# A change to a kernel

A Trainium2 kernel in Tile. Each change is traced through the code before it is run; then its result is given, and at the end why.

## The inputs

From the reference program:

~~~python
D_MODEL = 1024
BATCH = 1
SEQ = 2048
DEPTH = 1
N_MIXERS = 3
NORM_EPS = 1e-6
RW_HEAD = 64
RW_HEADS = D_MODEL // RW_HEAD
RW_WIDTH = RW_HEADS * RW_HEAD
RW_DECAY_RANK = 64
RW_AAA_RANK = 64
RW_VRES_RANK = 32
RW_GN_EPS = 64e-5
SSD_EXPAND = 2
SSD_WIDTH = SSD_EXPAND * D_MODEL
SSD_HEAD = 64
SSD_HEADS = SSD_WIDTH // SSD_HEAD
SSD_GROUPS = 8
SSD_STATE = 128
SSD_CONV = 4
SSD_CHUNK = 128
SSD_CONV_DIM = SSD_WIDTH + 2 * SSD_GROUPS * SSD_STATE
SB_HEAD = 64
SB_HEADS = D_MODEL // SB_HEAD
SB_WIDTH = SB_HEADS * SB_HEAD
SB_BLOCK = 128
SB_SCALE = 1.0 / math.sqrt(SB_HEAD)
kernel_name = "hybrid_rwkv7_ssd_stickbreak_trunk"
_drawn_inputs = setup_inputs
def setup_inputs(seed: int = 0) -> dict:
    key = jax.random.key(seed)
    kx, k0, k1, k2, k3 = jax.random.split(key, 5)
    inputs = {"x": jax.random.normal(kx, (BATCH, SEQ, D_MODEL), jnp.float32)}
    inputs.update(_rwkv_params(k0, "l0_", value_residual=False))
    inputs.update(_mamba2_params(k1, "l1_"))
    inputs.update(_stickbreak_params(k2, "l2_"))
    inputs.update(_rwkv_params(k3, "l3_", value_residual=True))
    return inputs
def setup_inputs(seed=0):
    import zlib
    import numpy as np
    out = dict(_drawn_inputs(seed))
    spreads = {}
    factors = {'l0_w_up': 5.356, 'l0_k_k': 2.77, 'l0_gn_w': 2.712, 'l0_gn_b': 8.0}
    for name, (base, spread) in spreads.items():
        noise = np.random.default_rng([zlib.crc32(name.encode()), seed]).standard_normal(out[name].shape)
        drawn = base * np.exp(spread * noise) if base else spread * noise
        out[name] = __import__('jax').numpy.asarray(drawn.astype(out[name].dtype))
    for name, factor in factors.items():
        out[name] = (out[name] * factor).astype(out[name].dtype)
    return out
~~~

## The kernel

This version passes the check below. Parts that the changes do not touch are left out, as marked.

~~~python
import math
from collections import deque
from contextlib import ExitStack
import concourse.bass as bass
import concourse.tile as tile
from concourse import mybir
F32 = mybir.dt.float32
F32R = mybir.dt.float32r
I32 = mybir.dt.int32
BF16 = mybir.dt.bfloat16
AF = mybir.ActivationFunctionType
ALU = mybir.AluOpType
AX = mybir.AxisListType
PSUM = bass.MemoryType.PSUM
DRAM = bass.MemoryType.DRAM
P = 128
D = 1024
NCT = D // P
HEADS = 16
N = 64
NP = 8
L = 32
TB = 256
NC = TB // L
NORM_EPS = 1e-6
GN_EPS = 64e-5
PARAMS = ("norm", "mu_r", "mu_w", "mu_k", "mu_v", "mu_a", "mu_g", "w0", "a0", "k_k", "k_a", "r_k", "gn_b")
PI = {n: i for i, n in enumerate(PARAMS)}
def rwkv7_kernel(ctx, tc, a, T):
    nc = tc.nc
    NB = T // TB
    NT = T // P
# ... lines 33 to 39 stand in the diff
        if op1 is None:
            nc.vector.tensor_scalar(out=out, in0=in0, scalar1=s1, scalar2=None, op0=op0)
        else:
            nc.vector.tensor_scalar(out=out, in0=in0, scalar1=s1, scalar2=s2, op0=op0, op1=op1)
    def act(out, in_, f, **k):
        nc.scalar.activation(out, in_, f, **k)
    cpool = ctx.enter_context(tc.tile_pool(name="cpool", bufs=1))
    dram = ctx.enter_context(tc.tile_pool(name="dram", bufs=1, space=DRAM))
# ... lines 48 to 51 left out
    mask = consts[:, 256:320]
    hsel = consts[:, 320:384].rearrange("p (i c) -> p i c", i=2)
    prm = cpool.tile([P, len(PARAMS), NCT], F32, name="prm")
    nc.sync.dma_start(prm, a["params"])
    def pr(n, i):
        return prm[:, PI[n], i : i + 1]
    dprm = cpool.tile([P, 4, NCT], F32, name="dprm")
    ts(dprm[:, 0], prm[:, PI["w0"]], 0.5, None, mul)
    ts(dprm[:, 1], prm[:, PI["a0"]], 0.5, None, mul)
    ts(dprm[:, 2], prm[:, PI["k_a"]], 0.5, None, mul)
    ts(dprm[:, 3], prm[:, PI["k_a"]], -0.5, 1.0, mul, add)
    rstd = cpool.tile([P, NT], F32, name="rstd")
    v_d = dram.tile([T, D], F32, name="v_d")
    vc_d = dram.tile([T, D], F32, name="vc_d")
    g_d = [dram.tile([P, NCT, TB], F32, name=f"g_d{b}") for b in range(NB)]
    lo_d = [dram.tile([P, TB], F32, name=f"lo_d{b}") for b in range(NB)]
    mk_d = [dram.tile([NCT, P, TB], F32, name=f"mk_d{b}") for b in range(NB)]
    mr_d = [dram.tile([NCT, P, TB], F32, name=f"mr_d{b}") for b in range(NB)]
    bn_d = [dram.tile([2, P, HEADS], F32, name=f"bn_d{b}") for b in range(NB)]
    pl_d = [dram.tile([P, NC, NP], F32, name=f"pl_d{b}") for b in range(NB)]
    ra_d = [dram.tile([NC // 2, P, NP, 2, 64], F32, name=f"ra_d{b}") for b in range(NB)]
    bk_d = [dram.tile([NC // 2, P, NP, 2, 64], F32, name=f"bk_d{b}") for b in range(NB)]
    def split(hi, lo, x):
        nc.scalar.copy(hi, x)
        tt(lo, x, hi.bitcast(F32), sub)
    def rsqrt(pool, out, x, shape, nm):
        y = pool.tile(shape, F32, name=nm + "y", tag="rq", bufs=4)
        t = pool.tile(shape, F32, name=nm + "t", tag="rq", bufs=4)
        h = pool.tile(shape, F32, name=nm + "h", tag="rq", bufs=4)
        ts(y.bitcast(I32), x.bitcast(I32), -0.5, 1597463007.0, mul, add)
        ts(h, x, -0.5, None, mul)
        for it in range(3):
# ... lines 84 to 96 stand in the diff
                    s = t2.tile([P, 512], F32, name=f"{nm}s{ct}{q}", tag="t2")
                    nc.sync.dma_start(s, src[ct * P : (ct + 1) * P, sl])
                    nc.scalar.copy(hi[ct][:, sl], s)
                    tt(lo[ct][:, sl], s, hi[ct][:, sl].bitcast(F32), sub)
            return hi, lo
        bcs = [None]
        def make_bc(b, nm):
            ps = ops.tile([P, TB], F32, name=f"bcp{nm}{b}", tag="bcp")
            for q in range(2):
                dg = hp.tile([P, P], F32, name=f"dg{nm}{b}{q}", tag="dg")
                ts(dg, ident, rstd[:, 2 * b + q : 2 * b + q + 1], None, mul)
                nc.tensor.matmul(ps[:, q * P : (q + 1) * P], ones, dg, start=True, stop=True)
            bc = hp.tile([P, TB + 1], F32, name=f"bc{nm}{b}", tag="bc")
            nc.scalar.copy(bc[:, 1:], ps)
            if b == 0:
                nc.gpsimd.memset(bc[:, 0:1], 0.0)
            else:
                nc.scalar.copy(bc[:, 0:1], bcs[0][:, TB : TB + 1])
            bcs[0] = bc
            return bc
        def make_h(b, ct, bc, nm):
            x = hp.tile([P, TB + 1], F32, name=f"x{nm}{b}{ct}", tag="x")
# ... lines 119 to 123 left out
            h = hp.tile([P, TB + 1], F32, name=f"h{nm}{b}{ct}", tag="h")
# ... lines 125 to 137 left out
        def load_mix(src, nm, b):
            hi, lo = mix_tiles(nm, b)
# ... lines 140 to 145 left out
        with ExitStack() as pa:
            hp = pa.enter_context(tc.tile_pool(name="hp", bufs=2))
            ops = pa.enter_context(tc.tile_pool(name="ops", bufs=1, space=PSUM))
            sp = pa.enter_context(tc.tile_pool(name="sp", bufs=2))
            cp = pa.enter_context(tc.tile_pool(name="cp", bufs=1))
            pps = pa.enter_context(tc.tile_pool(name="pps", bufs=3, space=PSUM))
            wl = cp.tile([P, NCT, P], F32, name="wl")
# ... lines 153 to 157 left out
            wv = wg = None
            for b in range(NB):
                ms = cp.tile([P, 2], F32, name=f"ms{b}", tag="ms")
                for q in range(2):
                    xn = sp.tile([P, D], F32, name=f"xn{b}{q}", tag="xn", bufs=1)
                    nc.scalar.dma_start(xn, a["x"][(2 * b + q) * P : (2 * b + q + 1) * P, :])
                    jk = sp.tile([P, D], BF16, name=f"jk{b}{q}", tag="jk", bufs=1)
                    act(jk, xn, AF.Square, accum_out=ms[:, q : q + 1])
                ms2 = cp.tile([P, 2], F32, name=f"msb{b}", tag="ms2")
                ts(ms2, ms, 1.0 / D, NORM_EPS, mul, add)
# ... lines 168 to 171 left out
                lps = pps.tile([P, TB], F32, name=f"lps{b}", tag="lps", bufs=1)
                for ct in range(NCT):
                    h, dx, xt = make_h(b, ct, bc, "a")
                    nc.tensor.matmul(lps, wl[:, ct], h, start=(ct == 0), stop=False)
                    nc.tensor.matmul(lps, mwl[:, ct], dx, start=False, stop=(ct == NCT - 1))
                    stt(xt, dx, pr("mu_v", ct), h, mul, add)
                    split(mvh[ct], mvl[ct], xt)
                    for nm, dst in (("k", mk_d), ("r", mr_d)):
                        mo = hp.tile([P, TB], F32, name=f"mo{nm}{b}{ct}", tag="mo")
                        stt(mo, dx, pr("mu_" + nm, ct), h, mul, add)
                        nc.sync.dma_start(dst[b][ct], mo)
                    stt(dx, dx, pr("mu_g", ct), h, mul, add)
                    split(mgh[ct], mgl[ct], dx)
                lo = sp.tile([P, TB], F32, name=f"lo{b}", tag="lo")
                act(lo[0:64], lps[0:64], AF.Tanh)
# ... lines 187 to 194 stand in the diff
                        ps = pps.tile([P, 512], F32, name=f"vps{b}{q}{n}", tag="vg")
                        proj(ps, lambda c: mvh[c][:, q * P : (q + 1) * P], lambda c: mvl[c][:, q * P : (q + 1) * P],
                             lambda c: wv[0][c][:, ns], lambda c: wv[1][c][:, ns])
                        vo = t2.tile([P, 8, N], F32, name=f"vo{b}{q}{n}", tag="t2")
                        nc.scalar.copy(vo, ps.rearrange("p (h n) -> p h n", n=N))
                        nc.sync.dma_start(v_d[rows, ns].rearrange("t (h n) -> t h n", n=N), vo)
                        mn = sp.tile([P, 8], F32, name=f"mn{b}{q}{n}", tag="mn")
                        nc.vector.tensor_reduce(mn, vo, AX.X, add)
                        ts(mn, mn, 1.0 / N, None, mul)
                        vc = t2.tile([P, 8, N], F32, name=f"vc{b}{q}{n}", tag="t2")
# ... lines 205 to 211 stand in the diff
                    sl = slice(i * P, (i + 1) * P)
                    proj(ps, lambda c: wg[0][c][:, sl], lambda c: wg[1][c][:, sl], lambda c: mgh[c], lambda c: mgl[c])
                    go = sp.tile([P, TB], F32, name=f"go{b}{i}", tag="go")
                    act(go, ps, AF.Tanh, scale=0.5)
                    stt(go, go, 1.0, ps, add, mul)
                    nc.sync.dma_start(g_d[b][:, 4 * (i % 2) + i // 2], go)
        with ExitStack() as pb:
            def pool(n, bufs, **k):
                return pb.enter_context(tc.tile_pool(name=n, bufs=bufs, reuse_waits="tile", **k))
            tp, kp, sm = pool("tp", 5), pool("kp", 10), pool("sm", 1)
            kps, aps_ = pool("kps", 3, space=PSUM), pool("aps", 1, space=PSUM)
            uph = sm.tile([P, D], F32R, name="uph")
            upl = sm.tile([P, D], F32R, name="upl")
            selb = sm.tile([80, NP * P], BF16, name="selb")
            for q in range(2):
                qs = slice(q * 512, (q + 1) * 512)
# ... lines 228 to 230 left out
                s = t2.tile([P, 512], F32, name=f"sels{q}", tag="t2")
                nc.scalar.dma_start(s[0:80], a["sel"][:, qs])
                nc.scalar.copy(selb[:, qs], s[0:80])
            rmask = sm.tile([P, NC, L], BF16, name="rmask")
            nc.gpsimd.memset(rmask, 1.0)
            nc.gpsimd.memset(rmask[:, :, 0:1], 0.0)
            rsT = sm.tile([80, TB], BF16, name="rsT")
            nc.gpsimd.memset(rsT, 0.0)
# ... lines 239 to 250 stand in the diff
                proj(ps, lambda c: wk[0][c][:, sl], lambda c: wk[1][c][:, sl], lambda c: mh[c], lambda c: ml[c])
                k = kp.tile([P, TB], F32, name=f"k{b}{p}", tag="k")
                nc.scalar.copy(k, ps)
                sq = tp.tile([P, TB], F32, name=f"sq{b}{p}", tag="sq", bufs=2)
                act(sq, ps, AF.Square, scale=pr("k_k", p))
                ks[b, p], sqs[b, p] = k, sq
            def sums(dst, src, b, p0):
                for p in range(p0, p0 + 2):
                    i, j = divmod(p, 4)
                    nc.tensor.matmul(dst[32 * j : 32 * j + 32], hsel[:, i], src.pop((b, p)), start=(i == 0), stop=(i == 1),
                                     tile_position=(0, 32 * j))
            def tokenmajor(src, b, nm):
                c = tp.tile([P, TB], F32, name=f"{nm}c{b}", tag="t")
                nc.scalar.copy(c, src)
                tr = aps_.tile([P, 2, 4, 32], F32, name=f"{nm}t{b}", tag="rb")
                for q in range(2):
                    nc.tensor.transpose(tr[:, q].rearrange("p j x -> p (j x)"), c[:, q * P : (q + 1) * P], ident)
                return tr[:, :, :, 0:4]
            def rs_a(b):
                tr = tokenmajor(st.pop(("ss", b)), b, "ss")
                ss = sm.tile([P, 2, 16], F32, name=f"ss{b}", tag="ss")
                ts(ss.rearrange("p q (j x) -> p q j x", x=4), tr, 1e-24, None, ALU.max)
                rs = sm.tile([P, 2, 16], F32, name=f"rsk{b}", tag="rsk")
                rsqrt(sm, rs, ss, [P, 2, 16], f"rk{b}")
                st["rs", b] = rs
            def rs_b(b):
                rs = st.pop(("rs", b))
                tr = aps_.tile([P, TB], F32, name=f"rtp{b}", tag="rb")
                for q in range(2):
                    nc.tensor.transpose(tr[0:16, q * P : (q + 1) * P], rs[:, q], ident)
                r1 = sm.tile([16, TB], F32, name=f"r1{b}", tag="r1")
                r2 = sm.tile([16, TB], BF16, name=f"r2{b}", tag="r2")
                nc.scalar.copy(rsT[0:16], tr[0:16])
                tt(r1, tr[0:16], rsT[0:16], sub)
                nc.scalar.copy(r2, r1)
                nc.scalar.copy(rsT[32:48], r2)
                tt(rsT[64:80], r1, r2, sub)
            def bn_out(b):
                tr = tokenmajor(st.pop(("bn", b)), b, "bn")
                bn = sm.tile([P, 2, HEADS], F32, name=f"bn{b}", tag="bn")
                for h in range(2):
                    nc.vector.tensor_copy(bn[:, :, 8 * h : 8 * h + 8].rearrange("p q (i j) -> p q i j", j=4),
                                          tr.rearrange("p q j (i h) -> p q h i j", h=2)[:, :, h])
                nc.sync.dma_start(bn_d[b].rearrange("q p h -> p q h"), bn)
            def load_lo(b):
# ... lines 296 to 298 left out
                xl = sm.tile([P, TB], F32R, name=f"xl{b}", tag="xl")
                split(xh, xl, s)
                st["lo", b] = xh, xl
                st["pl", b] = sm.tile([P, NC, NP], F32, name=f"plast{b}", tag="plast", bufs=2)
                st["bn", b] = aps_.tile([P, TB], F32, name=f"bnp{b}", tag="bnp")
            def chain_a(b, p):
                sl = slice(p * P, (p + 1) * P)
                xh, xl = st["lo", b]
# ... lines 307 to 319 stand in the diff
                act(ei, th, AF.Exp, scale=-1.0)
                e = tp.tile([P, NC, L + 1], F32, name=f"e{b}{p}", tag="e", bufs=1)
                nc.gpsimd.memset(e[:, :, 0:1], 1.0)
# ... lines 323 to 329 stand in the diff
                us[b, p] = u
                st["ch"] = th, ei, e, ta
            def chain_b(b, p):
                th, ei, e, ta = st["ch"]
                u, k = us[b, p], ks.pop((b, p))
                sl = slice(p * P, (p + 1) * P)
                rb = aps_.tile([P, TB], F32, name=f"rb{b}{p}", tag="rb")
                nc.tensor.matmul(rb, selb[:, sl], rsT, start=True, stop=True)
                kn = th
                stt(kn, k, pr("k_k", p), rb, mul, mul)
                ra = t2.tile([P, NC, 64], F32, name=f"ra{b}{p}", tag="t2")
                bk = t2.tile([P, NC, 64], F32, name=f"bk{b}{p}", tag="t2")
                ko = 0 if p < 4 else L
                tt(ra[:, :, L:], c3(kn), e[:, :, 0:L], mul)
                stt(bk[:, :, L - ko : 2 * L - ko], c3(kn), -0.5, c3(ta), mul, mul)
                tt(u, k, u, mul)
                tt(bk[:, :, ko : ko + L], c3(u), c3(ei), mul)
                mh, ml = st["mr", b]
# ... lines 348 to 356 stand in the diff
                    if b >= 0:
                        load_lo(b)
                    n = 0
                    def k_next():
                        nonlocal n
# ... lines 362 to 367 stand in the diff
                        if b >= 0:
                            chain_a(b, p)
                        k_next()
                        if p == 0:
                            k_next()
                            if b > 0:
                                sums(st["bn", b - 1], us, b - 1, 6)
                            if b >= 0:
                                rs_b(b)
# ... lines 377 to 383 stand in the diff
                            sums(st["ss", b + 1], sqs, b + 1, p)
                    if b + 1 < NB:
                        st["mr", b + 1] = load_mix(mr_d, "m1", b + 1)
                        rs_a(b + 1)
                    if b >= 0:
                        nc.sync.dma_start(pl_d[b], st["pl", b])
                sums(st["bn", NB - 1], us, NB - 1, 6)
                bn_out(NB - 1)
# ... lines 392 to 401 stand in the diff
            nc.gpsimd.memset(st, 0.0)
# ... lines 403 to 410 stand in the diff
            for ct in range(NCT):
                for q in range(2):
                    qs = slice(q * 512, (q + 1) * 512)
# ... lines 414 to 431 stand in the diff
            bns[g] = s2.tile([P, NC, 4], F32, name=f"bn{g}", tag="bn", bufs=3)
# ... lines 433 to 471 stand in the diff
                    bkt[g, i] = tbp.tile([P, 2, NP, 64], F32, name=f"bt{g}{i}", tag="bt")
                bt = bkt[g, i]
                ps = tps.tile([P, 4, P], F32, name=f"tps{g}{i}{w}", tag="tps")
                for p in range(4):
                    nc.tensor.transpose(ps[:, p], bks[g, i][:, 4 * w + p].rearrange("p c n -> p (c n)"), ident)
                with urgent():
                    for j in range(2):
                        for h in range(2):
# ... lines 480 to 511 stand in the diff
            i, j = divmod(c, 2)
# ... lines 513 to 552 stand in the diff
                        nc.scalar.copy(uv[rb, j, 4 * w : 4 * w + 4], gu[rb, 1])
        def r_d(ch, w):
            g, c, i, j, m, uv, ra = parts(ch)
            bt = bkt[g, i]
            dp = sps.tile([P, 4, N], F32, name=f"dp{ch}_{w}", tag="dp")
            for p in range(4):
                for h in range(2):
                    H = slice(64 * h, 64 * h + 64)
                    nc.tensor.matmul(dp[H, p], bt[H, j, 4 * w + p], uv[H, j, 4 * w + p], start=True, stop=True)
            with urgent():
                tt(S[w], S[w], dp, add)
                return tt(S[w], S[w], pls[g][:, c, 4 * w : 4 * w + 4][:, :, None].broadcast_to([P, 4, N]), mul)
        def r_y(ch):
            g, c, i, j, m, uv, ra = parts(ch)
            y = ybank[:, ch % 2]
            for p in range(4):
# ... lines 569 to 575 stand in the diff
            if c % 4 == 0:
                ys[t] = yp.tile([P, 4, 4, N], F32, name=f"y{t}", tag="y", bufs=2)
            with urgent():
                nc.scalar.copy(ys[t][:, c % 4], y)
        def tail_dve(t):
            y = ys[t]
            def big(nm):
                return yp.tile([P, 2, 4, N], F32, name=f"{nm}{t}", tag="big", bufs=2)
            def sml(nm):
                return yp.tile([P, 4, 4], F32, name=f"{nm}{t}", tag="sml", bufs=3)
            def bc(z):
                return z[:, :, :, None].broadcast_to([P, 2, 4, N])
            bn = bns[t // 2][:, 4 * (t % 2) : 4 * (t % 2) + 4]
            var, rst = sml("var"), sml("rst")
            hs = [slice(0, 2), slice(2, 4)]
            for i, x in enumerate(hs):
                sq = big(f"sq{i}_")
                act(sq, y[:, x], AF.Square)
                nc.vector.tensor_reduce(var[:, x], sq, AX.X, add)
            ts(var, var, 1.0 / N, GN_EPS, mul, add)
            rsqrt(yp, rst, var, [P, 4, 4], f"gr{t}")
            tok = v_d[t * P : (t + 1) * P].rearrange("(c t) (k x) -> t c k x", t=L, k=4)
            for i, x in enumerate(hs):
                v = big(f"v{i}_")
                for k in range(4):
                    nc.sync.dma_start(v[32 * k : 32 * k + 32].rearrange("t c p n -> t c (p n)"), tok[:, x, k])
                tt(y[:, x], y[:, x], bc(rst[:, x]), mul)
                tt(y[:, x], y[:, x], gw[:, None].broadcast_to([P, 2, 4, N]), mul)
                tt(v, v, bc(bn[:, x]), mul)
                tt(y[:, x], y[:, x], v, add)
        def tail_pe(t):
            y = ys.pop(t)
            b, q = t // 2, t % 2
            st = {}
            orow = slice(t * P, (t + 1) * P)
            def tr(k):
# ... lines 612 to 663 stand in the diff
                pro = g + 1 < NB
                if c == 0 and pro:
                    load_g(g + 1)
                    for i in range(4):
                        todo["m", i] = deque()
                        todo["t", i] = deque()
                nslot = 0
                def slot():
# ... lines 672 to 674 left out
                    if pro:
                        for kind, i in plan.get(k, ()):
                            if kind == "m" and not todo["m", i]:
                                load_q(g + 1, i)
                                todo["m", i].extend(prod_m(g + 1, i))
                                todo["t", i].extend(prod_t(g + 1, i))
                            todo[kind, i].popleft()[1]()
                    for k0, t in ((26, 2 * g), (8, 2 * g - 1)):
                        if t >= 0 and k0 <= k < k0 + 2:
                            if k == k0:
                                tails[t] = tail_pe(t)
# ... lines 686 to 692 stand in the diff
                    last = r_d(ch - 1, 1)
                    r_y(ch - 1)
                    if c == 4 and pro:
                        invert(g + 1, last.ins)
                    if c % 4 == 0:
                        tail_dve(ch // 4 - 1)
                    if ch % 2 == 0:
                        if ch // 2 + 1 < NCH // 2:
                            load_v(ch // 2 + 1)
                r_state(ch, 0)
                slot()
                r_u(ch, 0)
                slot()
                r_state(ch, 1)
                r_d(ch, 0)
                slot()
                r_u(ch, 1)
# ... lines 710 to 712 left out
            tail_dve(2 * NB - 1)
            while outs:
                outs.popleft()()
            tr, mm = tail_pe(2 * NB - 1)
            for fn in tr + mm:
                fn()
def layout(inputs, np):
    f = lambda k: np.asarray(inputs[k], dtype=np.float32) if inputs[k].dtype != np.float32 else np.asarray(inputs[k])
    x = f("x")[0]
    T = x.shape[0]
# ... lines 723 to 753 left out
def kernel(**inputs):
# ... lines 755 to 758 left out
    T = arrays["x"].shape[0]
# ... lines 760 to 766 left out
~~~

## The check

Each version is built for the chip and then run in the instruction-level simulator with its race detector on. The run must end, and the outputs must be finite and agree with the reference within bounds. A version can fail by a data race, a semaphore race, a deadlock, NaN or inf, wrong values, a read of memory that it has not written, or a refusal by the build. The simulator fills memory that was never written with NaN and refuses most reads of bytes that still belong to an earlier tile. Tile gives a tile its slot at its first write; tiles of one tag take their slots in the order in which the code first writes them, while other ready work may be reordered; a deadlock over slots is found when the kernel is built.

## Change 1, to the kernel above

~~~diff
--- before.py
+++ after.py
@@ -33,7 +33,7 @@
     NCH = T // L
     mul, add, sub = ALU.mult, ALU.add, ALU.subtract
     def stt(out, in0, s, in1, op0, op1):
-        nc.vector.scalar_tensor_tensor(out=out, in0=in0, scalar=s, in1=in1, op0=op0, op1=op1)
+        return nc.vector.scalar_tensor_tensor(out=out, in0=in0, scalar=s, in1=in1, op0=op0, op1=op1)
     def tt(out, in0, in1, op):
         return nc.vector.tensor_tensor(out=out, in0=in0, in1=in1, op=op)
     def ts(out, in0, s1, s2, op0, op1=None):
@@ -84,13 +84,79 @@
             tt(t, y, y, mul)
             tt(t, t, h, mul)
             stt(y if it < 2 else out, t, 1.5, y, add, mul)
+    ras, bks, ms_, zs, live, new = {}, {}, {}, {}, {}, {}
+    wa = ctx.enter_context(tc.tile_pool(name="wa", bufs=NCT))
+    def slot_a(tag, shape):
+        return lambda nm: wa.tile(shape, F32, name=nm, tag=tag)
+    new["r"] = slot_a("h", [P, NP, 2, 64])
+    new["m"] = slot_a("l", [P, 2, 2, 4, 64])
+    def urgent():
+        return tc.high_priority(offset=100000)
+    def load_q(g, i, what="kr"):
+        for x, t, d in (("k", bks, bk_d), ("r", ras, ra_d)):
+            if x in what:
+                t[g, i] = new[x](f"l{x}{g}{i}")
+                nc.sync.dma_start(t[g, i], d[g][i])
+    def prt(h, w):
+        o = 64 * h + 32 * w
+        return slice(o, o + 32), slice(64 * h + 32 * (1 - w), 64 * h + 32 * (1 - w) + 32)
+    def prod_m(g, i):
+        out = []
+        def mm(j, w):
+            if j == 0 and w == 0:
+                ms_[g, i] = new["m"](f"m{g}{i}")
+                if i == 0 and g:
+                    zs[g] = new["z"](f"z{g}")
+            m = ms_[g, i]
+            if w == 0:
+                live["mps"] = new["mps"](f"mps{g}{i}{j}")
+            ps = live["mps"]
+            for p in range(4):
+                for h in range(2):
+                    H = slice(64 * h, 64 * h + 64)
+                    nc.tensor.matmul(ps[H, w, p], bks[g, i][H, 4 * w + p, j], ras[g, i][H, 4 * w + p, j], start=True, stop=True)
+            if w == 1:
+                with urgent():
+                    tt(m[:, :, j].rearrange("p w x c -> p w x c"), ps, mask[:, None, None, :].broadcast_to([P, 2, 4, 64]), mul)
+                if j == 1:
+                    nd = dram.tile([32, L, L], F32, name=f"nd{g}_{i}")
+                    for h in range(2):
+                        for v in range(2):
+                            o = 16 * h + 8 * v
+                            nc.sync.dma_start(nd[o : o + 8].rearrange("x s t -> s x t"),
+                                              m[prt(h, v)[1], v, :, :, L:].rearrange("s c p t -> s (c p) t"))
+                    nc.sync.dma_start(zs[g][32 * i : 32 * i + 32], nd)
+        for j in range(2):
+            for w in range(2):
+                out.append((0.65, lambda j=j, w=w: mm(j, w)))
+        return out
+    def invert(g, after=None):
+        z = zs.pop(g)
+        with tc.issue_after(after) if after is not None else ExitStack():
+            substitute(g, z)
+        qd = dram.tile([P, L, L], F32, name=f"qd{g}")
+        nc.sync.dma_start(qd, z)
+        for i in range(4):
+            for h in range(2):
+                for w in range(2):
+                    o = 32 * i + 16 * h + 8 * w
+                    nc.sync.dma_start(ms_[g, i][prt(h, w)[1], w, :, :, L:].rearrange("s c p t -> s (c p) t"),
+                                      qd[o : o + 8].rearrange("x s t -> s x t"))
+    def substitute(g, z):
+        for j in range(L - 2, 0, -1):
+            w = L - 1 - j
+            tm = new["tm"](f"tm{g}{j}")
+            t3 = tm[:, 0 : j * w].rearrange("p (s t) -> p s t", t=w)
+            tt(t3, z[:, 0:j, j : j + 1].broadcast_to([P, j, w]), z[:, j : j + 1, j + 1 :].broadcast_to([P, j, w]), mul)
+            tt(z[:, 0:j, j + 1 :], z[:, 0:j, j + 1 :], t3, add)
+        nc.vector.memset(z.rearrange("p s t -> p (s t)")[:, 0 : L * L : L + 1], 1.0)
     with ExitStack() as p0:
-        wpool = p0.enter_context(tc.tile_pool(name="wpool", bufs=16))
+        wb = p0.enter_context(tc.tile_pool(name="wb", bufs=NCT))
         mix = p0.enter_context(tc.tile_pool(name="mix", bufs=NCT))
         t2 = p0.enter_context(tc.tile_pool(name="t2", bufs=4))
-        def load_w(src, nm):
-            hi = [wpool.tile([P, D], F32R, name=f"{nm}h{ct}", tag="wh") for ct in range(NCT)]
-            lo = [wpool.tile([P, D], F32R, name=f"{nm}l{ct}", tag="wl") for ct in range(NCT)]
+        def load_w(src, nm, pool):
+            hi = [pool.tile([P, D], F32R, name=f"{nm}h{ct}", tag="h") for ct in range(NCT)]
+            lo = [pool.tile([P, D], F32R, name=f"{nm}l{ct}", tag="l") for ct in range(NCT)]
             for q in range(2):
                 sl = slice(q * 512, (q + 1) * 512)
                 for ct in range(NCT):
@@ -187,8 +253,8 @@
                 nc.scalar.copy(lo[64:128], lps[64:128])
                 nc.sync.dma_start(lo_d[b], lo)
                 if wv is None:
-                    wv = load_w(a["w_v"], "wv")
-                    wg = load_w(a["w_g"], "wg")
+                    wv = load_w(a["w_v"], "wv", wa)
+                    wg = load_w(a["w_g"], "wg", wb)
                 for n in range(2):
                     for q in range(2):
                         rows, ns = slice((2 * b + q) * P, (2 * b + q + 1) * P), slice(n * 512, (n + 1) * 512)
@@ -205,7 +271,7 @@
                         tt(vc, vo, mn[:, :, None].broadcast_to([P, 8, N]), sub)
                         nc.sync.dma_start(vc_d[rows, ns].rearrange("t (h n) -> t h n", n=N), vc)
                 if b == NB - 1:
-                    wk = load_w(a["w_k"], "wk")
+                    wk = load_w(a["w_k"], "wk", wa)
                     mk = load_mix(mk_d, "m0", 0)
                 for i in range(NCT):
                     ps = pps.tile([P, TB], F32, name=f"gps{b}{i}", tag="vg")
@@ -239,12 +305,12 @@
             C = -0.5 * math.exp(-0.5)
             cb = sm.tile([P, 1], F32, name="cb")
             nc.gpsimd.memset(cb, C)
-            wr = load_w(a["w_r"], "wr")
+            wr = load_w(a["w_r"], "wr", wb)
             c3 = lambda z: z.rearrange("p (c l) -> p c l", l=L)
             ks, sqs, us, st = {}, {}, {}, {}
             def k_proj(b, p):
                 if p == 0:
-                    st["ss", b] = aps_.tile([P, TB], F32, name=f"ssp{b}", tag="ssp")
+                    st["ss", b] = aps_.tile([P, 2, TB], F32, name=f"ssp{b}", tag="ssp")[:, 0]
                 sl = slice(p * P, (p + 1) * P)
                 mh, ml = st["mk", b]
                 ps = kps.tile([P, TB], F32, name=f"kps{b}{p}", tag="kr")
@@ -307,13 +373,13 @@
                 plast = st["pl", b]
                 def t_(nm):
                     return tp.tile([P, TB], F32, name=f"{nm}{b}{p}", tag="t")
-                wa = [aps_.tile([P, TB], F32, name=f"wa{j}_{b}{p}", tag=f"wa{j}") for j in range(2)]
+                wup = [aps_.tile([P, TB], F32, name=f"wa{j}_{b}{p}", tag=f"wa{j}") for j in range(2)]
                 for k, (l, r) in enumerate(((uph, xh), (uph, xl), (upl, xh))):
                     for j in range(2):
                         H = slice(64 * j, 64 * j + 64)
-                        nc.tensor.matmul(wa[j], l[H, sl], r[H], start=(k == 0), stop=(k == 2))
+                        nc.tensor.matmul(wup[j], l[H, sl], r[H], start=(k == 0), stop=(k == 2))
                 th = t_("th")
-                act(th, wa[0], AF.Tanh, scale=0.5, bias=dprm[:, 0, p : p + 1])
+                act(th, wup[0], AF.Tanh, scale=0.5, bias=dprm[:, 0, p : p + 1])
                 act(th, th, AF.Identity, scale=C, bias=cb)
                 nc.vector.tensor_tensor_scan(th, rmask.rearrange("p c l -> p (c l)"), th, 0.0, mul, add)
                 ei = t_("ei")
@@ -323,7 +389,7 @@
                 act(e[:, :, 1:], c3(th), AF.Exp)
                 nc.gpsimd.tensor_copy(plast[:, :, p], e[:, :, L])
                 ta = t_("ta")
-                act(ta, wa[1], AF.Tanh, scale=0.5, bias=dprm[:, 1, p : p + 1])
+                act(ta, wup[1], AF.Tanh, scale=0.5, bias=dprm[:, 1, p : p + 1])
                 u = tp.tile([P, TB], F32, name=f"u{b}{p}", tag="u", bufs=3)
                 act(u, ta, AF.Identity, scale=dprm[:, 2, p : p + 1], bias=dprm[:, 3, p : p + 1])
                 stt(ta, ta, 1.0, ei, add, mul)
@@ -348,9 +414,13 @@
                 ps = kps.tile([P, TB], F32, name=f"rps{b}{p}", tag="kr")
                 proj(ps, lambda c: wr[0][c][:, sl], lambda c: wr[1][c][:, sl], lambda c: mh[c], lambda c: ml[c])
                 tt(ra[:, :, 0:L], c3(ps), e[:, :, 1:], mul)
-                stt(u, ps, pr("r_k", p), u, mul, mul)
+                last = stt(u, ps, pr("r_k", p), u, mul, mul)
                 for z, d in ((ra, ra_d), (bk, bk_d)):
                     nc.sync.dma_start(d[b][:, :, p].rearrange("i p c l -> p i c l"), z.rearrange("p (i c) l -> p i c l", c=2))
+                return last
+            new["k"] = slot_a("h", [P, NP, 2, 64])
+            new["z"] = slot_a("l", [P, L, L])
+            new["mps"] = lambda nm: aps_.tile([P, 2, 4, 64], F32, name=nm, tag="ssp")
             with tc.manual_schedule(engines={mybir.EngineType.PE}):
                 st["mk", 0] = mk
                 for b in range(-1, NB):
@@ -362,6 +432,13 @@
                         if b + 1 < NB and n < NP:
                             k_proj(b + 1, n)
                             n += 1
+                    if b == NB - 1:
+                        for what in "kr":
+                            for i in range(4):
+                                load_q(0, i, what)
+                        zs[0] = new["z"]("z0")
+                        tm0 = wa.tile([P, D], F32, name="tm0", tag="l")
+                        new["tm"] = lambda nm: tm0
                     for p in range(NP):
                         if p == NP - 1 and b + 2 < NB:
                             st["mk", b + 2] = load_mix(mk_d, "m0", b + 2)
@@ -377,7 +454,12 @@
                         if p == 1 and b > 0:
                             bn_out(b - 1)
                         if b >= 0:
-                            chain_b(b, p)
+                            last = chain_b(b, p)
+                        if b == NB - 1 and 1 <= p <= 4:
+                            for _, fn in prod_m(0, p - 1):
+                                fn()
+                        if b == NB - 1 and p == 6:
+                            invert(0, last.ins)
                         if p % 2 == 0 and p and b >= 0:
                             sums(st["bn", b], us, b, p - 2)
                         if p % 2 == 0 and b + 1 < NB:
@@ -392,10 +474,16 @@
     with ExitStack() as p1:
         def pool(n, bufs, **k):
             return p1.enter_context(tc.tile_pool(name=n, bufs=bufs, reuse_waits="tile", **k))
-        rap, bp, zp, mp, tbp, uvp, s2, c1, yp = (pool("rap", 7), pool("bp", 3), pool("zp", 1), pool("mp", 7), pool("tbp", 6),
-                                                 pool("uvp", 2), pool("s2", 2), pool("c1", 1), pool("yp", 1))
-        gups, sps, tps = pool("gups", 1, space=PSUM), pool("sps", 1, space=PSUM), pool("tps", 2, space=PSUM)
+        wop, tbp, bp, zp, uvp, s2, c1, yp = (pool("wop", 1), pool("tbp", 5), pool("bp", 3), pool("zp", 1), pool("uvp", 2),
+                                             pool("s2", 2), pool("c1", 1), pool("yp", 1))
+        sps, tps = pool("sps", 1, space=PSUM), pool("tps", 2, space=PSUM)
         ybank = sps.tile([P, 2, 4, N], F32, name="ybank")
+        gbank = sps.tile([P, 2, 4, N], F32, name="gbank")
+        gs = c1.tile([P, 4, N], F32, name="gs")
+        new["k"] = lambda nm: bp.tile([P, NP, 2, 64], F32, name=nm, tag="bk")
+        new["z"] = lambda nm: zp.tile([P, L, L], F32, name=nm, tag="z")
+        new["tm"] = lambda nm: zp.tile([P, 240], F32, name=nm, tag="tm")
+        new["mps"] = lambda nm: sps.tile([P, 2, 4, 64], F32, name=nm, tag="mps")
         S = []
         for w in range(2):
             st = c1.tile([P, 4, N], F32, name=f"S{w}")
@@ -403,8 +491,8 @@
             S.append(st)
         gw = c1.tile([P, 4, N], F32, name="gw")
         gb = c1.tile([P, NCT], F32, name="gb")
-        woh = c1.tile([P, NCT, D], F32R, name="woh")
-        wol = c1.tile([P, NCT, D], F32R, name="wol")
+        woh = wop.tile([P, NCT, D], F32R, name="woh")
+        wol = wop.tile([P, NCT, D], F32R, name="wol")
         def load_wo():
             nc.scalar.dma_start(gw, a["gn_w"].rearrange("p (h n) -> p h n", n=N))
             nc.vector.tensor_copy(gb.rearrange("p (j q) -> p j q", j=2), prm[:, PI["gn_b"]].rearrange("p (q j) -> p j q", j=2))
@@ -414,18 +502,10 @@
                     s = yp.tile([P, 512], F32, name=f"wos{ct}{q}", tag="big", bufs=2)
                     nc.scalar.dma_start(s, a["w_out"][ct * P : (ct + 1) * P, qs])
                     split(woh[:, ct, qs], wol[:, ct, qs], s)
-        ras, bks, ms_, bkt, zs = {}, {}, {}, {}, {}
-        pls, bns, ys, uvs, live = {}, {}, {}, {}, {}
+        bkt = {}
+        pls, bns, ys, uvs = {}, {}, {}, {}
         tails, outs = {}, deque()
-        PACE = {0: 6, 8: 0, 14: 0, 16: 0, 18: 0, 20: 0}
-        def urgent():
-            return tc.high_priority(offset=100000)
-        def load_q(g, i):
-            r = rap.tile([P, NP, 2, 64], F32, name=f"rl{g}{i}", tag="ra")
-            nc.sync.dma_start(r, ra_d[g][i])
-            k = bp.tile([P, NP, 2, 64], F32, name=f"bl{g}{i}", tag="bk")
-            nc.sync.dma_start(k, bk_d[g][i])
-            ras[g, i], bks[g, i] = r, k
+        PACE = {0: 18}
         def load_g(g):
             pls[g] = s2.tile([P, NC, NP], F32, name=f"pl{g}", tag="pl")
             nc.sync.dma_start(pls[g], pl_d[g])
@@ -433,39 +513,6 @@
             tok = bn_d[g].rearrange("q (c t) h -> t (q c) h", t=L)
             for k in range(4):
                 nc.sync.dma_start(bns[g][32 * k : 32 * k + 32], tok[:, :, 4 * k : 4 * k + 4])
-        def rows(h, w):
-            o = 64 * h + 32 * w
-            return slice(o, o + 32), slice(64 * h + 32 * (1 - w), 64 * h + 32 * (1 - w) + 32)
-        def prod_m(g, i):
-            out = []
-            def mm(j, w):
-                if j == 0 and w == 0:
-                    ms_[g, i] = mp.tile([P, 2, 2, 4, 64], F32, name=f"m{g}{i}", tag="m")
-                    if i == 0:
-                        zs[g] = zp.tile([P, L, L], F32, name=f"z{g}", tag="z")
-                m = ms_[g, i]
-                if w == 0:
-                    live["mps"] = sps.tile([P, 2, 4, 64], F32, name=f"mps{g}{i}{j}", tag="mps")
-                ps = live["mps"]
-                for p in range(4):
-                    for h in range(2):
-                        H = slice(64 * h, 64 * h + 64)
-                        nc.tensor.matmul(ps[H, w, p], bks[g, i][H, 4 * w + p, j], ras[g, i][H, 4 * w + p, j], start=True, stop=True)
-                if w == 1:
-                    with urgent():
-                        tt(m[:, :, j].rearrange("p w x c -> p w x c"), ps, mask[:, None, None, :].broadcast_to([P, 2, 4, 64]), mul)
-                    if j == 1:
-                        nd = dram.tile([32, L, L], F32, name=f"nd{g}_{i}")
-                        for h in range(2):
-                            for v in range(2):
-                                o = 16 * h + 8 * v
-                                nc.sync.dma_start(nd[o : o + 8].rearrange("x s t -> s x t"),
-                                                  m[rows(h, v)[1], v, :, :, L:].rearrange("s c p t -> s (c p) t"))
-                        nc.sync.dma_start(zs[g][32 * i : 32 * i + 32], nd)
-            for j in range(2):
-                for w in range(2):
-                    out.append((0.65, lambda j=j, w=w: mm(j, w)))
-            return out
         def prod_t(g, i):
             def tr(w):
                 if w == 0:
@@ -480,32 +527,12 @@
                             nc.scalar.copy(bt[64 * h : 64 * h + 64, j, 4 * w : 4 * w + 4],
                                            ps[64 * j : 64 * j + 64, :, 64 * h : 64 * h + 64])
             return [(0.45, lambda: tr(0)), (0.45, lambda: tr(1))]
-        def invert(g, after=None):
-            z = zs.pop(g)
-            with tc.issue_after(after) if after is not None else ExitStack():
-                substitute(g, z)
-            qd = dram.tile([P, L, L], F32, name=f"qd{g}")
-            nc.sync.dma_start(qd, z)
-            for i in range(4):
-                for h in range(2):
-                    for w in range(2):
-                        o = 32 * i + 16 * h + 8 * w
-                        nc.sync.dma_start(ms_[g, i][rows(h, w)[1], w, :, :, L:].rearrange("s c p t -> s (c p) t"),
-                                          qd[o : o + 8].rearrange("x s t -> s x t"))
-        def substitute(g, z):
-            for j in range(L - 2, 0, -1):
-                w = L - 1 - j
-                tm = zp.tile([P, 240], F32, name=f"tm{g}{j}", tag="tm", bufs=2)
-                t3 = tm[:, 0 : j * w].rearrange("p (s t) -> p s t", t=w)
-                tt(t3, z[:, 0:j, j : j + 1].broadcast_to([P, j, w]), z[:, j : j + 1, j + 1 :].broadcast_to([P, j, w]), mul)
-                tt(z[:, 0:j, j + 1 :], z[:, 0:j, j + 1 :], t3, add)
-            nc.vector.memset(z.rearrange("p s t -> p (s t)")[:, 0 : L * L : L + 1], 1.0)
         def load_v(d):
             uv = uvp.tile([P, 2, NP, N], F32, name=f"uv{d}", tag="uv")
             tok = vc_d[d * 2 * L : (d + 1) * 2 * L].rearrange("(c t) (h w x) -> t c h w x", t=L, h=2, w=2)
             for h in range(2):
                 for w in range(2):
-                    nc.sync.dma_start(uv[rows(h, w)[0], :, 4 * w : 4 * w + 4].rearrange("t c p n -> t c (p n)"), tok[:, :, h, w])
+                    nc.sync.dma_start(uv[prt(h, w)[0], :, 4 * w : 4 * w + 4].rearrange("t c p n -> t c (p n)"), tok[:, :, h, w])
             uvs[d] = uv
         def parts(ch):
             g, c = divmod(ch, NC)
@@ -513,40 +540,38 @@
             return g, c, i, j, ms_[g, i], uvs[ch // 2], ras[g, i]
         def r_state(ch, w):
             g, c, i, j, m, uv, ra = parts(ch)
-            gu = gups.tile([P, 2, 4, N], F32, name=f"gu{ch}_{w}", tag=f"gu{w}")
+            gu = gbank
             y = ybank[:, ch % 2]
             for p in range(4):
                 for h in range(2):
-                    rk, rb = rows(h, w)
+                    rk, rb = prt(h, w)
                     nc.tensor.matmul(gu[rb, 0, p], m[rk, w, j, p, L:], uv[rk, j, 4 * w + p], start=(p == 0), stop=False,
                                      tile_position=(rk.start, rb.start))
             for p in range(4):
                 for h in range(2):
                     H = slice(64 * h, 64 * h + 64)
-                    rk, rb = rows(h, w)
+                    rk, rb = prt(h, w)
                     nc.tensor.matmul(gu[rb, 0, p], ra[H, 4 * w + p, j, L:], S[w][H, p], start=False, stop=(p == 3),
                                      tile_position=(64 * h, rb.start))
                 for h in range(2):
                     H = slice(64 * h, 64 * h + 64)
-                    rk, rb = rows(h, w)
+                    rk, rb = prt(h, w)
                     nc.tensor.matmul(y[rk, p], ra[H, 4 * w + p, j, 0:L], S[w][H, p], start=(p == 0), stop=False,
                                      tile_position=(64 * h, rk.start))
-            gs = s2.tile([P, 4, N], F32, name=f"gs{ch}_{w}", tag="gs", bufs=2)
             with urgent():
                 for h in range(2):
-                    nc.scalar.copy(gs[rows(h, w)[1]], gu[rows(h, w)[1], 0])
-            live[ch, w] = gu, gs
+                    nc.scalar.copy(gs[prt(h, w)[1]], gu[prt(h, w)[1], 0])
         def r_u(ch, w):
             g, c, i, j, m, uv, ra = parts(ch)
-            gu, gs = live.pop((ch, w))
+            gu = gbank
             for p in range(4):
                 for h in range(2):
-                    rk, rb = rows(h, w)
+                    rk, rb = prt(h, w)
                     nc.tensor.matmul(gu[rb, 1, p], m[rb, w, j, p, L:], gs[rb, p], start=True, stop=True,
                                      tile_position=(rb.start, rb.start))
             with urgent():
                 for h in range(2):
-                    rb = rows(h, w)[1]
+                    rb = prt(h, w)[1]
                     if h == 0:
                         nc.vector.tensor_copy(uv[rb, j, 4 * w : 4 * w + 4], gu[rb, 1])
                     else:
@@ -569,7 +594,7 @@
                 for w in range(2):
                     for h in range(2):
                         H = slice(64 * h, 64 * h + 64)
-                        rk = rows(h, w)[0]
+                        rk = prt(h, w)[0]
                         nc.tensor.matmul(y[rk, p], m[H, w, j, p, 0:L], uv[H, j, 4 * w + p], start=False, stop=(p == 3),
                                          tile_position=(64 * h, rk.start))
             t = ch // 4
@@ -612,52 +637,51 @@
                 if k == 0:
                     st["oh"] = yp.tile([P, NCT, P], F32R, name=f"oh{t}", tag="oh")
                     st["ol"] = yp.tile([P, NCT, P], F32R, name=f"ol{t}", tag="ol")
-                    st["g"] = yp.tile([P, NCT, P], F32, name=f"gt{t}", tag="gt")
-                    nc.sync.dma_start(st["g"], g_d[b][:, :, q * P : (q + 1) * P])
-                oh, ol, gt = st["oh"], st["ol"], st["g"]
+                oh, ol = st["oh"], st["ol"]
+                gt = yp.tile([P, NCT, 2 * L], F32, name=f"gt{t}{k}", tag="gt")
+                nc.sync.dma_start(gt, g_d[b][:, :, q * P + 64 * k : q * P + 64 * k + 64])
                 ps = tps.tile([P, 2, 2, P], F32, name=f"yt{t}{k}", tag="tps")
                 for c in range(2):
                     for j in range(2):
                         nc.tensor.transpose(ps[:, c, j], y[:, 2 * k + c, 2 * j : 2 * j + 2].rearrange("p x n -> p (x n)"), ident)
                 tok = slice(64 * k, 64 * k + 64)
-                v4 = lambda z: z[:, :, tok].rearrange("p e (c t) -> p e c t", t=L)
+                gv = gt.rearrange("p e (c t) -> p e c t", t=L)
                 pv = ps.rearrange("p c j (x t) -> p (j x) c t", t=L)
                 with urgent():
                     tt(pv, pv, gb[:, :, None, None].broadcast_to([P, NCT, 2, L]), add)
-                    tt(v4(gt), pv, v4(gt), mul)
-                    nc.scalar.copy(oh[:, :, tok], gt[:, :, tok])
-                    tt(ol[:, :, tok], gt[:, :, tok], oh[:, :, tok].bitcast(F32), sub)
-            def mm(n, ct):
+                    tt(gv, pv, gv, mul)
+                    nc.scalar.copy(oh[:, :, tok], gt)
+                    tt(ol[:, :, tok], gt, oh[:, :, tok].bitcast(F32), sub)
+            def mm(n, ct, k):
                 ns = slice(n * 512, (n + 1) * 512)
-                if ct == 0:
-                    st[n] = sps.tile([P, 512], F32, name=f"ops{t}{n}", tag="ops")
+                if ct == 0 and k == 0:
+                    st[n] = sps.tile([P, 512], F32, name=f"ops{t}{n}", tag="ops", bufs=2)
                     st["x", n] = yp.tile([P, 512], F32, name=f"xr{t}{n}", tag="xr", bufs=2)
                     nc.sync.dma_start(st["x", n], a["x"][orow, ns])
                 ps, oh, ol = st[n], st["oh"], st["ol"]
                 e = 4 * (ct % 2) + ct // 2
-                for k, (l, r) in enumerate(((oh, woh), (oh, wol), (ol, woh))):
-                    nc.tensor.matmul(ps, l[:, e], r[:, ct, ns], start=(ct == 0 and k == 0), stop=(ct == NCT - 1 and k == 2))
-                if ct == NCT - 1:
+                l, r = ((oh, woh), (oh, wol), (ol, woh))[k]
+                nc.tensor.matmul(ps, l[:, e], r[:, ct, ns], start=(ct == 0 and k == 0), stop=(ct == NCT - 1 and k == 2))
+                if ct == NCT - 1 and k == 2:
                     x = st["x", n]
                     with urgent():
                         stt(x, ps, 0.5, x, mul, add)
                     nc.sync.dma_start(a["out"][orow, ns], x)
-            return [lambda: tr(0), lambda: tr(1)], [lambda n=n, ct=ct: mm(n, ct) for n in range(2) for ct in range(NCT)]
+            return ([lambda: tr(0), lambda: tr(1)],
+                    [lambda n=n, ct=ct, k=k: mm(n, ct, k) for n in range(2) for ct in range(NCT) for k in range(3)])
         plan = {}
-        for k, ss in ((("m", 0), (0, 0, 1, 1)), (("m", 1), (2, 2, 3, 3)), (("m", 2), (5, 5, 6, 6)), (("m", 3), (10, 10, 11, 11)),
-                      (("t", 0), (4, 4)), (("t", 1), (7, 8)), (("t", 2), (13, 14)), (("t", 3), (19, 20))):
+        for k, ss in ((("m", 0), (0, 1, 1, 2)), (("m", 1), (3, 4, 4, 5)), (("m", 2), (6, 7, 7, 8)), (("m", 3), (9, 10, 10, 11)),
+                      (("t", 0), (3, 6)), (("t", 1), (12, 13)), (("t", 2), (17, 18)), (("t", 3), (25, 26))):
             for x in ss:
                 plan.setdefault(x, []).append(k)
         with tc.manual_schedule(engines={mybir.EngineType.PE}):
             load_g(0)
             for i in range(4):
-                load_q(0, i)
-                for _, fn in prod_m(0, i) + prod_t(0, i):
+                for _, fn in prod_t(0, i):
                     fn()
-            invert(0)
-            load_wo()
             for d in range(min(2, NCH // 2)):
                 load_v(d)
+            load_wo()
             todo = {}
             for ch in range(NCH):
                 g, c = divmod(ch, NC)
@@ -686,7 +710,7 @@
                             tails[t][0][k - k0]()
                         if t >= 0 and k == k0 + 4:
                             outs.extend(tails.pop(t)[1])
-                    for _ in range(PACE.get(k, 1)):
+                    for _ in range(PACE.get(k, 2 + k % 2)):
                         if outs:
                             outs.popleft()()
                 if ch:
~~~

### Trace

1. Hunks in order.
   - `stt` returns its instruction.
   - Pool `wa` (8 slots each for tags "h" and "l") opens in `ctx`. `load_q`, `prod_m`, `invert`, `substitute` move up and draw tiles through `new[...]`. `rows` becomes `prt`, and `wb` replaces half of `wpool`.
   - wv and wk go to `wa`; wg and wr go to `wb`.
   - `ssp` grows to a full bank and is shared with `mps`.
   - `wa` in `chain_a` is renamed `wup`, and `chain_b` returns `last`.
   - At b = NB-1, group 0 is loaded, multiplied and inverted inside phase pb.
   - p1 loses `rap`/`mp`/`gups`; `wop`, `gbank` and one `gs` appear; `tbp` is 5, `tm` one slot, `ops` two banks.
   - `gt` is halved and allocated per half, `mm` is split in three, and `plan` and `PACE` are new.

2. Names. Could the pool `wa` be hidden by the old list `wa` in `chain_a`? That list is now `wup`, in all its printed uses. `rows, ns = slice(...)` in phase pa would have clobbered a function `rows`; the helper is `prt`. `new["k"]`, `new["z"]`, `new["mps"]` are set before the manual block and `new["tm"]` before `invert(0, last.ins)`. All four are reassigned in p1 before `prod_m(1, 0)`. `last` is bound by `last = chain_b(b, p)` under `b >= 0`, and b is 7 at its use. It is a DVE instruction, the engine of `substitute`.

3. `wa` tag "h", 4096 B each. wv fills 8, and wk follows after the b = 7 v projections. At b = 7, `for what in "kr"` takes four bk and four ra tiles of 4096 B: all 8. wk's last reader is `k_proj(7, 7)`, called in iteration b = 6, since calls at b = 7 fail `b + 1 < NB`. The printed body of `k_next` counts n to NP. PE order therefore frees the slots before `prod_m(0, 0)`, which first reads these tiles. In p1 group 1 needs four for ra; the four bk slots of group 0 come free after `prod_t(0, i)`, traced before the chunk loop. Group 2's ra at ch 8 slot 0 needs group 0's, last read in `r_state(7, ·)`. 4 + 4 = 8 holds.

4. Tag "l". Group 0 uses z0, tm0 and m0..m3, six of eight. Group 1's four m take two free slots, then those of z0 (last read by the `qd` DMA) and tm0. Group 2's m need group 0's, last read in `r_y(7)`, traced at the start of ch 8 before slot 0. No cycle. `tm0` holds 1024 elements against a largest j·w of 15·16 = 240, so the 240-wide p1 `tm` fits too. One slot only serialises DVE work.

5. Data of the early group. `load_q(0, ...)` reads `bk_d[0]` and `ra_d[0]`, written by `chain_b(0, 0..7)` seven blocks earlier, tracked as DRAM tiles. `prod_m(0, p - 1)` runs for p = 1..4, `invert` at p = 6, so all four `nd` transfers into z0 precede the substitution. `if i == 0 and g` skips z for g = 0, where `zs[0]` already exists.

6. PSUM in pb: `kr` 3, then ssp, rb, bnp, wa0, wa1: 8 banks. `[P, 2, TB]` is 2048 B, as is `mps`, so the shared tag keeps one bank. ssp of block 7 is drained by `tokenmajor` in `rs_a(7)`, traced at the end of b = 6, before `mps` is first written. In p1: ybank, gbank, mps, dp, ops 2, tps 2 = 8.

7. Does sharing `gbank` break accumulation? For w = 0, `prt` gives rb at 32 and 96; for w = 1, at 0 and 64. The Trainium skill's PSUM page says `first_mm` clears the bank only on the quadrants written, so the w halves do not touch each other's bits. Inside one w, p = 0 clears, p = 1..3 find clear bits and overwrite, and the S products then add. `r_u` clears only after the `gs` copy, which its operand `gs[rb, p]` forces.

8. Collisions on `gbank`. `r_u(ch, 0)` writes quadrants 1 and 3, then ACT and DVE read them while `r_state(ch, 1)` wants quadrants 0 and 2. That page reports different quadrants running clean, and Tile also serialises two engines in one bank of a tensor. PE against PE: `r_state(ch+1, 0)` returns to quadrant 1 from rows 0..31 where `r_u(ch, 0)` wrote from rows 32..63. Between them `r_d(ch, 0)` reads `uv`, copied out of `r_u`'s result, so the earlier write has landed. For w = 1, `r_d(ch, 1)` stands likewise before `r_state(ch+1, 1)`. Neighbouring writes by other row tiles reach other quadrants, which that page's measured collision does not cover.

9. `gs` as one tile: w = 0 writes and reads partitions 32..63 and 96..127, w = 1 the rest. `r_u(ch, w)` precedes the next write of the same rows, and the tile's WAR is tracked. Every row read has been written.

10. `bp` with 3 slots under the new plan. bk0 lives over slots 0–6, bk1 3–13, bk2 6–18, bk3 9–26. Slot 6 has three; slot 9 has bk1, bk2, bk3. Tight but enough. Every m list has four entries and every t list two; m3 ends at slot 11, before `invert` at c = 4 (slot 16, taking four slots per chunk; the line computing k is left out).

11. `tbp` with 5: at slot 3 the four bt of g and the new one make five. t1 at 12 follows the last use of bt[g,0] (start of c = 2); t2 at 17 follows bt[g,1] (start of c = 4); t3 at 25 follows bt[g,2] (start of c = 6). At the next slot 3 bt[g,3] is already done.

12. Tails: can one-slot `oh` and `gt` deadlock? 48 products enter at k = 12; slots 12–29 pop 45, so `tr(0)` at k = 26 comes with 13 old ones left. The new `oh` copy waits for them, `gt` of the second half waits on that copy, and its tps slot stays held. PE itself goes on: the deque is FIFO, the last old product issues at k = 31 ahead of any new one, and no other transpose needs tps before the next slot 3. At k = 8, ten remain and are gone at k = 11; t1 at 12 comes after. `popleft` order closes the circle.

13. Shapes: `gt` is [P, 8, 64], `gv` and `pv` both [P, 8, 2, 32], and the g_d slice is 64 wide. Both halves of `oh` are written before a product reads `oh[:, e]`.

14. Space in p1, bytes: wa 65536, wop 65536, tbp 20480, bp 12288, zp 5056, uvp 8192, s2 896, c1 4128, yp 27072; sum 209184. With cpool's visible 2144 that is 211328 against about 212,800. The earlier p1 sum was 209120, only 64 less. Phase pb keeps 128 KiB of weights as before.

15. Weighing. No step ends in a fault. The riskiest access is `gbank` rewritten by the next chunk's first matmuls while earlier results are evacuated; the `uv` operand of `r_d` closes it. Residual doubt lies in the slim space margin and the late release of `oh`. The forecast is a pass.

Verdict before the run: it passes the check (chance of passing: 79 in 100).

### Result

The version passed the check.

## Why change 1 passed

A near version deadlocked:

~~~text
DeadlockException: Deadlock detected!
Tile lk13_13185 (needed by I-13186, InstDMACopy from kernel.py::99) is waiting for a slot of tag 'bk' of pool 'bp' (bufs=3); all of that tag's slots are held by lk10_12805, lk11_12910, lk12_13059.
Tile gt01_13973 (needed by I-13974, InstDMACopy from kernel.py::642) is waiting for a slot of tag 'gt' of pool 'yp' (bufs=1); all of that tag's slots are held by gt00_13952.
Tile pl2_14103 (needed by I-14104, InstDMACopy from kernel.py::511) is waiting for a slot of tag 'pl' of pool 's2' (bufs=2); all of that tag's slots are held by pl0_12613, pl1_12772.
[cut]
~~~

From that version to this one:

~~~diff
--- before.py
+++ after.py
@@ -672,5 +672,5 @@
         plan = {}
         for k, ss in ((("m", 0), (0, 1, 1, 2)), (("m", 1), (3, 4, 4, 5)), (("m", 2), (6, 7, 7, 8)), (("m", 3), (9, 10, 10, 11)),
-                      (("t", 0), (12, 13)), (("t", 1), (14, 15)), (("t", 2), (17, 18)), (("t", 3), (25, 26))):
+                      (("t", 0), (3, 6)), (("t", 1), (12, 13)), (("t", 2), (17, 18)), (("t", 3), (25, 26))):
             for x in ss:
                 plan.setdefault(x, []).append(k)
~~~

It could most easily have broken at pool `bp`, which has three slots for tag 'bk'. A tile of group g+1 takes its slot at `load_q` and holds it until the second `prod_t` transpose has read it.

With `(("t", 0), (3, 6))`, tile 0 is last read at slot 6. Slot 6 itself holds tiles 0, 1 and 2. The load for `("m", 3)` at slot 9 then finds tile 0's slot free, and tiles 1, 2 and 3 fill the pool.

The near version had `(("t", 0), (12, 13))` and `(("t", 1), (14, 15))`. Its message names the result: lk13 waits for tag 'bk', held by lk10, lk11 and lk12. The engine order of PE is fixed by `tc.manual_schedule(engines={mybir.EngineType.PE})`, so the m3 products at slot 9 stand before the t0 transposes at 12 and 13. Those products need lk13, lk13 needs a slot, and the first release lies behind them.

The waits of gt01 and pl2 are likely consequences. The wait for 'bk' and its three holders come from the message; the PE order that closes the cycle comes from the code's `plan`.

The trace in hindsight. Step 10 decided it: its lifetimes recount to three live tiles at slot 6 and three at slot 9. Step 15 gives the riskiest place to `gbank`; the near run puts the narrow margin in `bp`.



Recounted: step 12's 45 pops, 13 left at 26 and ten at 8; step 14's 209184 and 209120.

The run settles step 14's space doubt and step 12's late release of `oh`. Step 8's PE writes from different row tiles into other quadrants of one bank stay open on the chip (not run): the PSUM page also quotes AWS that different row tiles cannot access one bank at the same time.

Steps 10 to 12 rest on the left-out line that computes k.

To carry over. When a slot plan under a fixed PE order is changed, list each tile's first load and last PE read by slot, and check that no load needs a slot whose release stands later in that order than the load's own consumer.
